# A change to a kernel

A Trainium2 kernel in raw Bass. Each change is traced through the code before it is run; then its result is given, and at the end why.

## The inputs

From the reference program:

~~~python
D_MODEL = 1024
BATCH = 1
SEQ = 512
DEPTH = 2
GRID_W = 64
CTX_LEN = 256
QBLK = 128
ROPE_THETA = 10000.0
EPS = 1e-6
POOL_GROUPS = 4
POOL_CH = 64
POOL_DIM = POOL_GROUPS * POOL_CH
POOL_WINDOWS = (2, 4, 8, 16)
HEAD_DIM = 64
GQA_HEADS = 12
GQA_KV_HEADS = 4
GQA_GROUP = GQA_HEADS // GQA_KV_HEADS
GQA_Q_DIM = GQA_HEADS * HEAD_DIM
GQA_KV_DIM = GQA_KV_HEADS * HEAD_DIM
L0_IN = POOL_DIM + GQA_Q_DIM + 2 * GQA_KV_DIM
L0_MIX = POOL_DIM + GQA_Q_DIM
MLA_HEADS = 8
MLA_NOPE = 64
MLA_ROPE = 32
MLA_QK = MLA_NOPE + MLA_ROPE
MLA_V = 64
MLA_Q_LORA = 384
MLA_KV_LORA = 256
NA_HEADS = 8
NA_HEAD_DIM = 64
NA_DIM = NA_HEADS * NA_HEAD_DIM
NA_ROWS = 8
NA_COLS = 16
L1_IN = MLA_Q_LORA + MLA_KV_LORA + MLA_ROPE + 3 * NA_DIM
L1_MIX = MLA_HEADS * MLA_V + NA_DIM
FFN_DIM = -(-8 * D_MODEL // (3 * 256)) * 256
DEPTH_2 = 1
N_HEADS = D_MODEL // HEAD_DIM
N_MOBA = N_HEADS // 4
N_FOX = (N_HEADS - N_MOBA) // 2
N_DIL = N_HEADS - N_MOBA - N_FOX
N_ALIBI = N_MOBA + N_DIL
def setup_inputs(seed=0):
    out = dict(first_inputs(seed))
    for name, value in second_inputs(seed + 1).items():
        if name != "x":
            out[name + "_2"] = value
    return out
def setup_inputs(seed=0):
    import zlib
    import numpy as np
    out = dict(_drawn_inputs(seed))
    spreads = {}
    factors = {'l0_norm_mix': 3.039,
     'l0_pool_scale': 3.076,
     'l0_q_gain': 8.0,
     'l0_k_gain': 8.0,
     'l1_norm_mix': 6.691,
     'l1_mla_q_a_gain': 8.0,
     'l1_mla_kv_a_gain': 4.081,
     'l1_mla_q_gain': 8.0,
     'l1_mla_k_gain': 8.0,
     'l1_na_q_gain': 8.0,
     'l1_na_k_gain': 8.0,
     'l1_na_rpb': 8.0,
     'attn_norm_2': 2.983,
     'q_gain_2': 6.324,
     'k_gain_2': 6.273,
     'out_gain_2': 37.494,
     'mlp_norm_2': 10.606}
    for name, (base, spread) in spreads.items():
        noise = np.random.default_rng([zlib.crc32(name.encode()), seed]).standard_normal(out[name].shape)
        drawn = base * np.exp(spread * noise) if base else spread * noise
        out[name] = jnp.asarray(drawn.astype(out[name].dtype))
    for name, factor in factors.items():
        out[name] = (out[name] * factor).astype(out[name].dtype)
    return out
~~~

## The kernel

This version passes the check below. Parts that the changes do not touch are left out, as marked.

~~~python
from contextlib import ExitStack
import numpy as np
import concourse.bass as bass
from concourse import mybir
ALU = mybir.AluOpType
ACT = mybir.ActivationFunctionType
F32 = mybir.dt.float32
F32R = mybir.dt.float32r
AX_X = mybir.AxisListType.X
P = 128
D = 1024
KD = D // P
TX, TC = 512, 256
T = TX + TC
# ... lines 15 to 29 left out
RING = 4
X_ONLY = ((0, TX),)
X_CTX = ((0, TX), (TX, TC))
def shape_tables():
# ... lines 34 to 62 left out
    for g, w in enumerate(POOL_W):
        for lo_t, n in ((0, TX), (TX, TC)):
            t = np.arange(n)
            cnt = np.clip(t - w // 2 + w, 0, n) - np.clip(t - w // 2, 0, n)
# ... lines 67 to 88 left out
FFN_CHUNKS = split_width(FFN // P, 8)
FFN_CHUNKS0 = [(0, 2)] + [(2 + f0, nf) for f0, nf in split_width(FFN // P - 2, 4)]
SLOTS = {0: 4, 1: 4}
LOW_WORDS = T + 2 * TX + 2 * T + 5 * T
LOW_AT = (4096, 5632, 4864, 6400, 0, 1792, 2560, 3328)
FF2_CHUNKS = split_width(FF2 // P, 8)
def build(nc, A, out):
    with ExitStack() as ctx:
# ... lines 97 to 106 left out
        raw = sb("raw", [P, RING, KD, P])
# ... lines 108 to 118 left out
        low_plain = nc.alloc_sbuf_tensor_at("low_plain", [P, LOW_WORDS], F32, offset=at_low)
# ... lines 120 to 145 left out
        def part(base, at, *dims):
            n = int(np.prod(dims))
            v = base[:, at:at + n]
            if len(dims) == 1:
                return v
            return v.rearrange("p (a b) -> p a b", a=dims[0])
# ... lines 152 to 233 left out
        landed = [sem(f"landed{i}") for i in range(RING)]
        raw_free = [sem(f"raw_free{i}") for i in range(RING)]
# ... lines 236 to 240 left out
        plan = {}
        cnt = {"r": 0, "u": 0, "g": 0, "a": 0, "p": 0, "pair": 0, "w4": None}
# ... lines 243 to 249 left out
        ring_total = []
        unit_ring = []
        def use_ring(n_dmas=1):
            r = cnt["r"]
            cnt["r"] += 1
            before = ring_total[r - RING] if r >= RING else 0
            ring_total.append(before + 16 * n_dmas)
            return r
        def plan_unit(key, split=True, n_dmas=1, r=None):
            if r is None:
                r = use_ring(n_dmas)
            u = None
            if split:
                u = cnt["u"]
                cnt["u"] += 1
                unit_ring.append(r)
            plan[key] = (u, r, cnt["g"])
            cnt["g"] += 1
        def plan_aux(key, group=None):
            if group is None:
                group = cnt["g"]
                cnt["g"] += 1
            plan[key] = (cnt["a"], group)
# ... lines 273 to 283 stand in the diff
            plan_aux(("xin", m))
        for i in (1, 2):
            for q in range(4):
                plan["ada", 0, i, q] = (None, None, cnt["g"])
            cnt["g"] += 1
            if i == 1:
# ... lines 290 to 299 left out
        def plan_hosted_norm(n):
            early, late = HOSTED[n]
# ... lines 302 to 310 left out
        def plan_inputs(st, units, vts, sums, two=(), ada=(), deferred=None, rings=()):
            seq = []
            open_group = None
            early = None
            for n in range(len(units) + 2):
                if n < len(units):
                    plan_unit((st, "U", n), True, 2 if n in two else 1, rings[n] if n < len(rings) else early)
                    early = None
# ... lines 319 to 329 left out
                elif n < len(ada) and ada[n]:
                    early = use_ring(2 if n + 1 in two else 1)
# ... lines 332 to 347 left out
        at = 0
        for name, n in (("c", 8), ("c_ctx", 8), ("an2", 8), ("mn2", 8), ("pscale", 2), ("qa", 3), ("kva", 2),
                        ("og2", 8), ("q2", 8), ("k2", 8), ("q0", 1), ("k0", 1), ("nq", 1), ("nk", 1),
# ... lines 351 to 359 left out
        for i in range(2):
            S0[i] = item(i, k0T[:, i], vc("k0"), T, blk64, rope=True)
        for t, n in enumerate(L0_Q):
            a = 6 * (t // 3) + t % 3
            L0_COLS[n] = [(256 + HD * a, HD), (256 + HD * (a + 3), HD)]
            S0[n] = item(2 + t, q0T[:, t], vc("q0"), T, blk64, rope=True)
# ... lines 366 to 374 stand in the diff
        plan_aux(("pool", 0))
        plan_aux(("pool", 1))
        def plan_square(key, ada=()):
            early = None
            n_dmas = 5 if key == ("wout", 0) else 1
            for m in range(KD):
                plan_unit(key + (m,), n_dmas=n_dmas, r=early)
                early = None
# ... lines 383 to 389 stand in the diff
        def plan_section(l, c, first, tiles):
            sec = dict(l=l, c=c, first=first, pairs=tiles // 2, p0=cnt["p"], pair0=cnt["pair"], u=cnt["u"],
                       base=2 * wslot(cnt["u"]), g=cnt["g"], sets=[], tiles=CHUNKS[l][c][0],
                       opening=not any(("sec", l, i) in plan for i in range(c)))
            for i in range(sec["pairs"]):
                for kind in ("gate", "up"):
                    sec["sets"].append(dict(kind=kind, p=cnt["p"], pair=cnt["pair"], tile=first + 2 * i,
                                            before=cnt["w4"], r=(use_ring(), use_ring())))
                    cnt["w4"] = sec["sets"][-1]["r"][0]
                    cnt["p"] += 1
                cnt["pair"] += 1
            if SLOTS[l] == 4 and 7 * len(sec["sets"]) % 4:
                flips.append(cnt["u"])
# ... lines 403 to 415 left out
        FAST = (0, 1)
        CHUNKS = {0: FFN_CHUNKS0 if 0 in FAST else FFN_CHUNKS, 1: FFN_CHUNKS}
# ... lines 418 to 593 left out
        PA1 = take_plain(Pairs("att1", latent_units(), 4, 1, 1, T, X_ONLY))
# ... lines 595 to 599 left out
        for n in range(PA3.n + 9):
# ... lines 601 to 614 left out
            if 3 <= n < PA3.n + 3:
                PA3.take(("pv", n - 3))
        PH = {}
        def stage_sems(st, *names):
            for n in names:
                PH[st, n] = sem(f"{st}_{n}")
        stage_sems("set", "means", "inv", "xact", "gain", "rest", "xnorm", "cload", "ones", "staged", "cond", "tables", "zero", "rows", "cols", "xload", "padrow", "pad", "poolw", "poolz",
                   "silu", "b", "icnt", "band", "steps", "mats", "cszero", "mod", "halves", "tri")
        stage_sems("staged", *[f"{i}{q}" for i in (1, 2, 3) for q in range(4)])
        stage_sems("in0", "pooling", "pooled", "pooly", "pooldone")
        stage_sems("in1", "kr")
        stage_sems("in2", "fg", "cum", "evac", "gate")
        stage_sems("norm5", "inv")
        stage_sems("latent", "hi", "lo")
# ... lines 629 to 634 stand in the diff
            for i, name in enumerate(names):
                s = sem(name)
                total = 0
                for st, counts in stages:
                    PH[st, name.split("_")[-1]] = s
                    BASE[st, name.split("_")[-1]] = total
                    total += counts[i]
        def input_counts(sums, vts):
            n = len(sums)
            stops = sum(1 for it in sums.values() if it["stop"])
            ropes = sum(1 for it in sums.values() if it["rope"])
# ... lines 646 to 649 left out
        shared_sems(("pair_scores", "pair_max", "pair_prob", "pair_turned", "pair_pta", "pair_ptd", "pair_pv", "pair_ofree",
                     "pair_rs", "pair_rst", "pair_rsm", "pair_rb", "pair_nrm", "pair_hi", "pair_lo"),
                    [(C.st, (C.n, 2 * C.n, 2 * C.n, len(C.by), C.n_act, C.n_dve, C.n, len(C.use), C.tiles, C.tiles, C.tiles)
                      + (C.tiles * len(C.spread),) * 2 + n_split) for C, n_split in ((PA0, (12, 12)), (PA1, (0, 0)), (PA2, (4, 4)), (PA3, (8, 8)))])
        stage_sems("att3", "slope", "foxtab", "cumrow", "foxrow", "rowfree", "square", "added", "gsum", "gcopy", "gstd",
                   "gdiag", "gspread", "scaled", "gated", "slopetab")
        shared_sems(("res_x", "res_sq", "res_ssq"), [("res0", (4, 0, 0))] + [(f"res{i}", (KD,) * 3) for i in range(1, 6)])
        shared_sems(("norm_std", "norm_diag", "norm_tmp", "norm_hi", "norm_h"), [(f"norm{i}", (1, 1, KD, KD, KD)) for i in range(6)])
        shared_sems(("ffn_act", "ffn_prod", "ffn_hi", "ffn_lo"),
                    [(f"ffn{i}", ((2 if i in FAST else n // P),) * 2 + (n // P,) * 2)
                     for i, n in enumerate((FFN, FFN, FF2))])
        stage_sems("fast", "sum", "hi", "lop", "lod", "done", "copy", "out", "silu", "hid", "full", "tsum", "thi", "tlo")
        flat_scr = scr[:].rearrange("p a b -> p (a b)")
        W1, W2, W4 = (part(flat_scr, 3072 + 512 * i, 4, P) for i in range(3))
# ... lines 664 to 669 stand in the diff
            if s >= 4:
                return part(low, LOW_AT[7] + (0 if w is whi else 3 * 512) + 512 * (s - 4), 4, P)
            return w[:, s // 2, 4 * (s % 2):4 * (s % 2) + 4, :]
        def slot_of(sec, i):
            i -= 7 * sec["p0"]
            if SLOTS[sec["l"]] == 7:
                return i % 7 if i % 7 >= 4 else (sec["base"] + i % 7) % 4
            return (sec["base"] + i) % 4
        def blocks(st):
            r1, r2 = (raw[:, r % RING] for r in st["r"])
# ... lines 680 to 704 left out
        def t_sum(l, a, half):
            return low_pair(low_plain, half, *T_AT[a]) if l == 0 else full_pair(1, half, *T_AT[a])
# ... lines 707 to 709 left out
            hi, lo, k = T_ROWS[a]
            k += 2 * half
            return hi[:, k:k + 2, TX:T], lo[:, k:k + 2, TX:T]
        def t_piece(l, a, j):
            return tuple(v[:, j % 2] for v in t_pieces(l, a, j // 2))
        def when(what, count):
# ... lines 716 to 721 stand in the diff
                return raw_free[r % RING], r // RING + 1
            return unit_done, u + 1 + 4 * j
        def auxiliary(key):
            return aux_done, plan[key][0] + 1
        def group_of(key):
            return plan[key][-1]
# ... lines 728 to 731 left out
        def ps(key, n=T, rows=P):
# ... lines 733 to 735 left out
        def _(sp):
# ... lines 737 to 740 left out
            def load_ada(l, i, q):
                w = A[f"l{l}_ada_w"].rearrange("(k p) n -> p k n", p=P)
                r = plan["ada", l, i, q][1]
                if r >= RING:
                    sp.wait_ge(raw_free[r % RING], r // RING)
                sp.dma_start(raw[:, r % RING].rearrange("p (a b) c -> p a (b c)", a=2),
                             w[:, 2 * q:2 * q + 2, 512 * i:512 * i + 512]).then_inc(landed[r % RING], 16)
            with nc.allow_non_contiguous_dma(reason="small vectors"):
# ... lines 749 to 751 left out
                sp.dma_start(ident, A["mats"][:, 0]).then_inc(PH["set", "cond"], 16)
                sp.wait_ge(*when(("set", "zero"), 1))
                for key, src in (("c", two("c", P)), ("c_ctx", rows_of("c_ctx"))):
                    sp.dma_start(vrow[VC[key]:VC[key] + KD, 1, :], src).then_inc(PH["set", "cond"], 16)
                for q in range(RING):
                    load_ada(0, 0, q)
                sp.dma_start(ones_d, A["mats"][:, 1]).then_inc(PH["set", "ones"], 16)
# ... lines 759 to 761 left out
                for name in ("l0_ada_b", "l0_norm_mix", "l0_norm_ffn", "l1_ada_b", "l1_norm_mix", "l1_norm_ffn"):
                    n = A[name].shape[0] // P
                    sp.dma_start(vrow[at:at + n, 0, :], rows_of(name)).then_inc(PH["set", "rows"], 16)
                    at += n
                for key, src in (("an2", two("attn_norm_2", P)),
# ... lines 767 to 772 left out
                    sp.dma_start(vrow[VC[key]:VC[key] + n, 1, :], src).then_inc(PH["set", "rows"], 16)
                for key, name in (("q0", "l0_q_gain"), ("k0", "l0_k_gain"), ("nq", "l1_na_q_gain"), ("nk", "l1_na_k_gain")):
                    for i in range(2):
                        sp.dma_start(vrow[VC[key]:VC[key] + 1, 1, HD * i:HD * i + HD],
                                     A[name].rearrange("(a p) -> a p", a=1)).then_inc(PH["set", "rows"], 16)
                for key, name in (("mq", "l1_mla_q_gain"), ("mk", "l1_mla_k_gain")):
                    sp.dma_start(vrow[VC[key]:VC[key] + 1, 1, 0:HD],
                                 A[name].rearrange("(a p) -> a p", a=1)[:, 0:HD]).then_inc(PH["set", "rows"], 16)
                for q in range(4):
                    load_staged(2, q)
            def columns(name):
                return A[name].rearrange("(k p) n -> p k n", p=P)
            def load(r, blocks, j=0, rows=KD):
                if r >= RING:
                    sp.wait_ge(raw_free[r % RING], r // RING + j)
                at = 0
                for src, width in blocks:
                    ins = sp.dma_start(raw[:, r % RING, 0:rows, at:at + width], src)
                    ins.then_inc(landed[r % RING], 16)
# ... lines 792 to 798 stand in the diff
                    if n == 0 or n > len(ada_groups) or ada_groups[n - 1] in (None, LAST_GAIN):
                        load(plan[st, "U", n][1], [(w[:, :, c:c + m], m) for c, m in cols[n]])
                    if n < len(hosted):
                        ada(*hosted[n])
                    if st == "in0" and n == 1:
                        for q in range(4):
                            load_staged(3, q)
                        sp.dma_start(mats[:, 2:6], A["mats"][:, 2:6]).then_inc(PH["set", "mats"], 16)
                    if n < len(ada_groups) and ada_groups[n] not in (None, LAST_GAIN):
                        load(plan[st, "U", n + 1][1], [(w[:, :, c:c + m], m) for c, m in cols[n + 1]])
                        ada(*ada_groups[n])
            def square_with_ada(key, w, rows, ada_groups):
                def tile(m):
                    if key == ("wout", 0):
                        paired_rows(m)
# ... lines 814 to 822 stand in the diff
                r = plan["wout", 0, m][1]
                cols = slice(P * m, P * m + P)
                heads = A["l0_w_out"][POOL_ROWS:, :].rearrange("(g h j p) n -> h p g j n", g=2, h=2, j=3)
                if r >= RING:
                    sp.wait_ge(raw_free[r % RING], r // RING)
                sp.dma_start(raw[:, r % RING, 0:2, :], columns("l0_w_out")[:, 0:2, cols]).then_inc(landed[r % RING], 16)
                for h in range(2):
                    for g in range(2):
                        sp.dma_start(raw[HD * h:HD * h + HD, r % RING, 2 + 3 * g:5 + 3 * g, :],
                                     heads[h][:, g, :, cols]).then_inc(landed[r % RING], 16)
            def relative_rows(t):
                with nc.allow_non_contiguous_dma(reason="small table"):
                    for head in (2 * t, 2 * t + 1):
                        for r in range(TX // GRID):
                            src = bass.AP(pad_dram.tensor, (head * 15 + 7 - r) * 47, [[1, 16], [47, 8], [1, 32]])
                            sp.dma_start(rpb_rows[16 * r:16 * r + 16, head % 4].rearrange("p (a b) -> p a b", a=8),
# ... lines 839 to 864 left out
            def ffn(l, ups, down, chunks):
                for c, (f0, nf) in enumerate(chunks):
                    per = 4 // len(ups)
                    hosted = HOSTED[1 + 2 * l] if c == 0 and l < 2 else ()
                    done = 1 if hosted else 0
# ... lines 870 to 875 left out
                    r0 = plan["up", l, c, 4 * done][1]
                    with sp.Fori(0, nf // per - done) as j:
                        for b in range(4):
                            w = ups[b % len(ups)]
                            m = f0 + per * done + b // len(ups)
                            load(r0 + b, [(w[:, :, bass.ds((j * per + m) * P, P)], P)], j)
                    if l == 0 and c == len(chunks) - 1:
                        square_with_ada(("down", l, c), down[:, f0:f0 + nf], nf, ADA_DOWN0)
                        continue
                    r0 = plan["down", l, c, 0][1]
                    with sp.Fori(0, 2) as j:
                        for b in range(4):
                            load(r0 + b, [(down[:, f0:f0 + nf, bass.ds((j * 4 + b) * P, P)], P)], j, rows=nf)
# ... lines 889 to 894 stand in the diff
            inputs("in1", "l1_w_in", L1_COLS, hosted=HOSTED[2])
            for i, (w, width) in enumerate(((wq[:, 0], 768), (wq[:, 1], 768), (wq[:, 2], 768), (wkv[:, 0], 1024))):
                r = LATW[i]
# ... lines 898 to 908 stand in the diff
            square_matrix("w_out_2", 2)
            up2 = A["w_up_2"].rearrange("a (k p) n -> p (a k) n", p=P)
            down2 = A["w_down_2"].rearrange("a (k p) n -> p (a k) n", p=P)
            ffn(2, [up2], down2, FF2_CHUNKS)
            for t in range(4):
                sp.wait_ge(*when(("fin", "copy"), t + 1))
                sp.dma_start(out[0, P * t:P * t + P, :], ostage[:, t, :]).then_inc(PH["fin", "out"], 16)
            sp.wait_ge(*when(("fin", "out"), 64))
        @block.gpsimd
        def _(pool):
# ... lines 919 to 923 left out
            with nc.allow_non_contiguous_dma(reason="small table"):
                pool.dma_start(zrow[0:NAH * 15, :], A["l1_na_rpb"].rearrange("h r c -> (h r) c")).then_inc(PH["set", "padrow"], 16)
# ... lines 926 to 930 left out
            def lower(u, j=0):
                r = unit_ring[u]
                kh = half_tiles(u)
                for half, k in enumerate((0, kh)):
# ... lines 935 to 937 left out
                    ins.then_inc(raw_free[r % RING] if half else lo_half, 1)
# ... lines 939 to 947 left out
            def fast_lowers(sec):
                for st in sec["sets"]:
                    p = st["p"]
                    a11, a12, a21, a22 = blocks(st)
                    for q, src in ((0, a11), (1, a12), (6, a22)):
                        s = slot_of(sec, 7 * p + q)
                        pool.wait_ge(PH["fast", "hi"], 7 * p + q + 1)
                        if q == 6:
                            pool.wait_ge(PH["fast", "lod"], 3 * p + 3)
                        ins = pool.tensor_tensor(half_slot(wlo, s), src, half_slot(whi, s).bitcast(F32), ALU.subtract)
                        if q == 6:
                            ins.then_inc(raw_free[st["r"][1] % RING], 1)
                        else:
                            ins.then_inc(PH["fast", "lop"], 1)
# ... lines 962 to 985 left out
            def local_tables():
                for t in range(4):
                    for h in range(2):
                        slot = (2 * t + h) % 4
                        if t < 2:
                            if h == 0:
                                pool.wait_ge(*when(("att1", "scores"), 4 * (t + 1)))
# ... lines 993 to 1121 left out
        def _(act):
            n_split = cnt["u"]
            def upper(u, j=0):
                r = unit_ring[u]
                act.wait_ge(landed[r % RING], ring_total[r] + 16 * j)
# ... lines 1127 to 1135 left out
            def fast_upper(sec, i):
# ... lines 1137 to 1139 left out
                if q == 0:
                    r = st["r"][0]
                    act.wait_ge(landed[r % RING], ring_total[r])
                elif 2 <= q <= 5:
                    act.wait_ge(PH["fast", "sum"], 4 * p + (2, 1, 3, 4)[q - 2])
                act.activation(half_slot(whi, slot_of(sec, i)), (a11, a12, W2, W1, a21, W4, a22)[q],
                               ACT.Copy).then_inc(PH["fast", "hi"], 1)
            def fast_next(sec, i):
# ... lines 1148 to 1150 left out
                elif i < end + 4:
                    u, half = sec["u"] + (i - end) // 2, (i - end) % 2
                    if half == 0:
                        r = unit_ring[u]
                        act.wait_ge(landed[r % RING], ring_total[r])
                    upper_half(u, half)
            def fast_section(sec):
                l, n = sec["l"], FAST_N[sec["l"]]
                h, s1, mid, sg, hid = fast_parts(n)
                done, out = PH["fast", "done"], PH["fast", "out"]
                def hidden_tiles(st, i):
                    act.wait_ge(PH["fast", "hid"], 2 * st["pair"] + 2)
# ... lines 1163 to 1166 left out
                for at, st in enumerate(sec["sets"]):
                    p = st["p"]
                    b1 = banks(sec, st)[0]
                    for q in range(7):
                        act.wait_ge(done, 7 * p + q + 1)
                        if q == 0:
# ... lines 1173 to 1176 left out
                            act.activation(s1, b1, ACT.Copy).then_inc(PH["fast", "copy"], 1)
                        fast_next(sec, 7 * p + q + SLOTS[l])
                        if st["kind"] == "up" and q == 0:
                            act.wait_ge(out, 4 * (p - 1) + 4)
                            act.activation(sg, sg, ACT.Silu).then_inc(PH["fast", "silu"], 1)
# ... lines 1182 to 1185 left out
            def fast_operands(l, half):
                for at, a in enumerate(T_ORDER):
                    act.wait_ge(PH["fast", "tsum"], T_BEFORE[l] + 4 * half + (4 if l == 0 else at + 1))
                    act.activation(t_pieces(l, a, half)[0], t_sum(l, a, half), ACT.Copy).then_inc(PH["fast", "thi"], 1)
            def fast_ffn(l, chunks, ranges, last_i):
# ... lines 1191 to 1194 left out
                for c, (f0, nf) in enumerate(chunks):
# ... lines 1196 to 1215 left out
                    for m in range(KD):
                        act.wait_ge(*product_of(("down", l, c, m)))
# ... lines 1218 to 1238 left out
            def ada(l, i):
                act.wait_ge(*product_of(("ada", l, i, 3)))
                turn = ADA_ORDER.index((l, i))
                if turn >= 2:
                    act.wait_ge(*auxiliary(("adaT",) + ADA_ORDER[turn - 2]))
# ... lines 1244 to 1257 left out
            def norm(i, ranges, shift, second=None):
# ... lines 1259 to 1271 left out
                for k in range(KD):
# ... lines 1273 to 1278 left out
                    if l in FAST:
                        ins.then_inc(PH["fast", "full"], 1)
                        act.wait_ge(PH["fast", "full"], T_BEFORE[l] + k + 1)
# ... lines 1282 to 1364 left out
            def turned_copy(C, n, g):
# ... lines 1366 to 1370 left out
                if n >= 2:
                    act.wait_ge(*when((C.st, "pv"), n - 1))
# ... lines 1373 to 1395 left out
            def latent_rows():
# ... lines 1397 to 1400 left out
                for n in range(LAT + 2):
                    key = ("lat", "rows", n)
                    latent = n < LAT_Q
                    if n < LAT:
                        act.wait_ge(*auxiliary(key))
                        for r in LATW[0:3] if n == LAT_Q - 1 else LATW[3:] if n == LAT - 1 else ():
                            act.sem_inc(raw_free[r % RING], 1)
# ... lines 1408 to 1441 left out
            def local_attention():
                C = PA2
                for n in range(C.n + 5):
                    turned_copy(C, n - 2, 0)
                    exponentials(C, n)
                    if n in LATENT_SPLIT:
                        t = LATENT_SPLIT[n]
                        act.wait_ge(*when(("att1", "nrm"), t + 1))
# ... lines 1450 to 1456 left out
            def causal_attention():
                C = PA3
                done = 0
                for n in range(C.n + 10):
# ... lines 1461 to 1481 left out
                    for gi in group_end(at) if at is not None else ():
                        a, b, w = GROUPS3[gi]
                        for m in range(a, b):
                            t = ORDER3[m]
                            if t in FOX_TILES:
                                act.wait_ge(*when(("att3", "gated"), FOX_TILES.index(t) + 1))
# ... lines 1488 to 1500 left out
            def ffn(l, chunks, ranges, last_i):
# ... lines 1502 to 1504 left out
                for c, (f0, nf) in enumerate(chunks):
                    key0 = ("up", l, c, 0)
                    u0 = plan[key0][0]
                    if c:
                        act.wait_ge(unit_done, plan["down", l, c - 1, KD - 1][0] + 1)
# ... lines 1510 to 1555 left out
                    for m in range(KD):
                        act.wait_ge(*product_of(("down", l, c, m)))
# ... lines 1558 to 1567 left out
            act.dma_start(xtok[:, 0:4, :], A["x"].rearrange("a (t p) d -> p (a t) d", p=P)).then_inc(PH["set", "xload"], 16)
            act.dma_start(xtok[:, 4:6, :], A["ctx"].rearrange("a (t p) d -> p (a t) d", p=P)).then_inc(PH["set", "cload"], 16)
# ... lines 1570 to 1596 left out
            act.dma_start(halves[0:12], A["mats"][0:12, 6]).then_inc(PH["set", "halves"], 16)
# ... lines 1598 to 1613 left out
            with nc.allow_non_contiguous_dma(reason="small vectors"):
                act.dma_start(rope[:], A["rope"][:, 0:2]).then_inc(PH["set", "tables"], 16)
                act.dma_start(dT, A["icnt"]).then_inc(PH["set", "icnt"], 16)
                act.dma_start(bfox[:], A["b_forget_2"].rearrange("a b -> b a")).then_inc(PH["set", "b"], 16)
                act.wait_ge(*when(("set", "poolz"), 1))
                for g in range(4):
                    o = HD * (g % 2)
                    act.dma_start(poolw[o:o + HD, g // 2, o:o + HD], A["l0_pool_w"][g]).then_inc(PH["set", "poolw"], 16)
# ... lines 1622 to 1639 left out
            act.dma_start(rope[:, 0, 0:256], A["tokrope"]).then_inc(PH["lat", "cos"], 16)
            for i, name in enumerate(("l1_mla_q_gain", "l1_mla_k_gain")):
                act.dma_start(rgain[i], bass.AP(A[name].tensor, HD, [[0, P], [1, MROPE]])).then_inc(PH["lat", "gain"], 16)
# ... lines 1643 to 1651 left out
            act.dma_start(namask, A["namask"].rearrange("p a b -> p (a b)")).then_inc(PH["att2", "mask"], 16)
# ... lines 1653 to 1657 left out
            act.dma_start(band12[:], A["band"][:, 1:3, 0:TX]).then_inc(PH["set", "band"], 16)
# ... lines 1659 to 1677 left out
            act.dma_start(band0, A["band"][:, 0, 0:TX]).then_inc(PH["set", "tri"], 16)
            act.dma_start(sel[0:N_FOX], A["sel"]).then_inc(PH["set", "tri"], 16)
            act.dma_start(tri, A["band"][:, 3, 3 * P:4 * P]).then_inc(PH["set", "tri"], 16)
# ... lines 1681 to 1684 left out
        def _(pe):
# ... lines 1686 to 1688 left out
            def unit(key, rhi, rlo, ranges, k_tiles=KD, j=0, h_ready=None, between={}, order=None):
# ... lines 1690 to 1694 left out
                for at, k in enumerate(order):
                    if max(order[0:at + 1]) >= half_tiles(u) and (at == 0 or max(order[0:at]) < half_tiles(u)):
                        pe.wait_ge(raw_free[r % RING], r // RING + 1 + j)
# ... lines 1698 to 1708 left out
            def first_units(keys, ranges_of, h_ready, rhs=(hhi, hlo), order=range(KD), after=0, between={}):
# ... lines 1710 to 1715 left out
                for at, i in steps:
                    k, (u, _, g) = order[at], plan[keys[i]]
                    if at == 0 and max(order[0:KD // 2]) >= 4 or at == 4:
                        pe.wait_ge(raw_free[plan[keys[i]][1] % RING], plan[keys[i]][1] // RING + 1)
# ... lines 1720 to 1724 left out
                        pe.matmul(o, wlo[:, wslot(u), k], rhs[0][:, k, t0:t0 + w], start=False, stop=False)
                        mm = pe.matmul(o, whi[:, wslot(u), k], rhs[0][:, k, t0:t0 + w], start=False, stop=at == KD - 1)
                    if at == KD - 1:
                        mm.then_inc(unit_done, 1)
                    if i == len(keys) - 1 and at in between:
                        between[at]()
# ... lines 1731 to 1745 stand in the diff
                for q in range(4):
                    pe.wait_ge(PH["staged", f"{i}{q}"], 16)
                    for k in range(2):
                        cg = 2 * (q % 2) + k
                        mm = pe.matmul(G[g % 4][32 * cg:32 * cg + 32, 0:512], cs[:, 2 * q + k, :], staged(i, q)[:, k],
                                       start=q < 2, stop=q >= 2)
                mm.then_inc(PH["set", "staged"], 1)
            def ada_turn(l, i):
                a, g = plan["adaT", l, i]
                turn = ADA_ORDER.index((l, i))
# ... lines 1756 to 1761 left out
            def latent_rows():
                for r in LATW:
                    pe.wait_ge(landed[r % RING], ring_total[r])
# ... lines 1765 to 1831 left out
            def inputs(st, sums, vts, rhs, n_units, ranges_of, h_ready=None, deferred=None):
                vs = sorted(vts)
                for op, n in plan[st, "seq"]:
# ... lines 1835 to 1838 left out
                    if op == "U":
# ... lines 1840 to 1842 left out
                        elif n == 0:
                            late = {0: lambda: ada_staged(3), 1: lambda: ada_turn(*LAST_GAIN)} if st == "in0" else {}
# ... lines 1845 to 1916 left out
            def pair_values(C, m):
# ... lines 1918 to 1930 left out
                mm.then_inc(PH[C.st, "pv"], 1)
# ... lines 1932 to 2019 left out
            def fast_section(sec):
                n = FAST_N[sec["l"]]
                h = n // 2
                done, out = PH["fast", "done"], PH["fast", "out"]
# ... lines 2024 to 2028 left out
                for at, st in enumerate(sec["sets"]):
# ... lines 2030 to 2032 left out
                    for q in range(7):
                        s = slot_of(sec, 7 * p + q)
                        if 2 <= q <= 4:
                            pe.wait_ge(PH["fast", "lod"], 3 * p + q - 1)
                        elif q >= 5:
                            r = st["r"][q - 5]
                            pe.wait_ge(raw_free[r % RING], r // RING + 1)
                        else:
                            pe.wait_ge(PH["fast", "lop"], 2 * p + q + 1)
                        if at == 0 and q in (0, 1, 3, 5):
                            take_group(sec["g"] + (q + 1) // 2)
                        elif q == 0 and at >= 2:
                            pe.wait_ge(PH["fast", "copy"], p - 1)
                        elif at and q in (1, 3, 5):
                            pe.wait_ge(out, 4 * (p - 1) + {1: 1, 3: 3, 5: 4}[q])
                        for j in range(4):
                            if at == 0 and sec["opening"] and q == 2 and j % 2 == 0:
                                pe.wait_ge(PH["fast", "tlo"], T_BEFORE[sec["l"]] + 2 * j + 4)
# ... lines 2051 to 2054 left out
                        mm.then_inc(done, 1)
            def fast_ffn(l, chunks, ranges, h_ready):
                for c, (f0, nf) in enumerate(chunks):
# ... lines 2058 to 2063 left out
                    if sets_of(l, c):
                        fast_section(plan["sec", l, c])
                        p = sets_of(l, c)[-1]["p"]
                        pe.wait_ge(PH["fast", "copy"], p + 1)
                    down_pair(l, c, nf, f0, ranges, p)
                    groups = ADA_DOWN0 if l == 0 and c == len(chunks) - 1 else ()
                    for b in range(1, KD):
                        if b > 1:
                            if p is not None and b < 4:
                                pe.wait_ge(PH["fast", "out"], 4 * p + b + 1)
                            unit(("down", l, c, b), ahi, alo, ranges, k_tiles=nf)
# ... lines 2075 to 2078 left out
            def down_pair(l, c, nf, f0, ranges, p):
                for ks in (range(max(nf - 2, 1)), range(max(nf - 2, 1), nf)):
                    for b in range(2):
                        u, r, g = plan["down", l, c, b]
                        for k in ks:
                            if k == 0:
                                pe.wait_ge(lo_half, u + 1)
                                if p is not None and b:
                                    pe.wait_ge(PH["fast", "out"], 4 * p + 1)
                                take_group(g)
                            if k == half_tiles(u):
                                pe.wait_ge(raw_free[r % RING], r // RING + 1)
# ... lines 2091 to 2099 left out
            def ffn(l, chunks, ranges, h_ready):
                per = 4 if l == 2 else 2
                tiles = 0
                for c, (f0, nf) in enumerate(chunks):
# ... lines 2104 to 2114 left out
                    done = 1 if c == 0 else 0
# ... lines 2116 to 2124 left out
                        unit(("down", l, c, b), ahi, alo, ranges, k_tiles=nf, h_ready=first if b == 0 else None)
                    for b in range(4, 8):
                        unit(("down", l, c, b), ahi, alo, ranges, k_tiles=nf)
# ... lines 2128 to 2192 left out
            pe.wait_ge(*when(("att1", "ofree"), len(PA1.use)))
# ... lines 2194 to 2221 left out
        def _(dve):
# ... lines 2223 to 2256 left out
            def norm(i, ranges, gain, shift):
# ... lines 2258 to 2272 left out
                for k in range(KD + 1):
                    if k < KD:
                        if k >= 2:
                            dve.wait_ge(*when((f"norm{i}", "h"), k - 1))
                        if k >= 2 and l in FAST:
                            dve.wait_ge(PH["fast", "full"], T_BEFORE[l] + k - 1)
# ... lines 2279 to 2311 left out
            def inputs(st, sums, vts, n_units, vdst, extra=None, ada_groups=(), evacuate={}):
                vs = sorted(vts)
                done = rotated = 0
                for n in range(1, n_units + 2):
# ... lines 2316 to 2323 left out
                    if n - 1 in sums and sums[n - 1]["stop"]:
                        it, key = sums[n - 1], (st, "S", n - 1)
                        w = it["n"]
                        dve.wait_ge(*when((st, "std"), done + 1))
# ... lines 2328 to 2383 left out
            def pair_copies(C, n):
                if 0 <= n < C.n and len(C.groups[n]) > 1:
# ... lines 2386 to 2388 left out
                    if n >= 2:
                        dve.wait_ge(*when((C.st, "pv"), n - 1))
# ... lines 2391 to 2393 left out
                if 0 <= m < C.n:
                    dve.wait_ge(*when((C.st, "pv"), m + 1))
                    dve.tensor_copy(C.units[m]["out"], C.bank(("pv", m))[:, 0:P]).then_inc(PH[C.st, "ofree"], 1)
# ... lines 2397 to 2473 left out
            def plain_output(C, t, out_at, o, sums):
                dve.wait_ge(*when((C.st, "rb"), t + 1))
                dve.wait_ge(*when((C.st, "ofree"), C.use["pv", 4 * t + 3] + 1))
# ... lines 2477 to 2504 left out
            def causal_attention():
                C = PA3
                slopes = 0
                for n in range(C.n + 10):
                    if n < C.n and n % 4 == 0:
                        at = n // 4
                        t = ORDER3[at]
                        if t in FOX_TILES:
                            dve.wait_ge(*when(("att3", "foxtab"), 2 * FOX_TILES.index(t) + 2))
# ... lines 2514 to 2528 left out
                    if at is not None:
                        dve.wait_ge(*when(("att3", "rb"), at + 1))
                        dve.wait_ge(*when(("att3", "ofree"), C.use["pv", 4 * at + 3] + 1))
# ... lines 2532 to 2612 left out
            def fast_sum(st, which):
                p = st["p"]
                a11, a12, a21, a22 = blocks(st)
                done = PH["fast", "sum"]
                if which == 0:
                    if p:
                        dve.wait_ge(PH["fast", "lod"], 3 * p - 1)
                    r = st["r"][1]
                    dve.wait_ge(landed[r % RING], ring_total[r])
# ... lines 2622 to 2667 left out
            def fast_section(sec):
                l, n = sec["l"], FAST_N[sec["l"]]
                h, s1, mid, sg, hid = fast_parts(n)
                done, out, mult = PH["fast", "done"], PH["fast", "out"], PH["fast", "hid"]
# ... lines 2672 to 2731 left out
                    dve.tensor_tensor(lo, t_sum(l, a, half), hi.bitcast(F32), ALU.subtract).then_inc(PH["fast", "tlo"], 1)
# ... lines 2733 to 2763 left out
                        residual_tiles(lambda m: ("down", l, c, m), last_i, ranges, gate, ADA_DOWN0 if l == 0 else ())
# ... lines 2765 to 2821 left out
                        residual_tiles(lambda m: ("down", l, c, m), last_i, ranges, gate, ADA_DOWN0 if l == 0 else ())
# ... lines 2823 to 2974 left out
    return sum(1 for it in sums.values() if it["stop"] and it["s"] < s)
def exact_before(sums, s):
    return sum(1 for it in sums.values() if it["exact"] and it["s"] < s)
# ... lines 2978 to 3001 left out
~~~

## The check

Each version is built for the chip and then run in the instruction-level simulator with its race detector on. The run must end, and the outputs must be finite and agree with the reference within bounds. A version can fail by a data race, a semaphore race, a deadlock, NaN or inf, wrong values, a read of memory that it has not written, or a refusal by the build. The simulator fills memory that was never written with NaN and refuses most reads of bytes that still belong to an earlier tile.

## Change 1, to the kernel above

~~~diff
--- before.py
+++ after.py
@@ -273,11 +273,17 @@
             cnt["a"] += 1
             return group
         def plan_ada(l, i):
+            if (l, i) in STAGED:
+                for q in range(4):
+                    plan["ada", l, i, q] = (None, None, cnt["g"])
+                cnt["g"] += 1
+                return
             for q in range(4):
                 plan_unit(("ada", l, i, q), split=False)
                 if q:
                     cnt["g"] -= 1
                     plan["ada", l, i, q] = plan["ada", l, i, q][:2] + (cnt["g"] - 1,)
+        STAGED = [(1, 9), (1, 5), (1, 11)]
         plan_aux("cond")
         plan_ada(0, 0)
         for m in range(4):
@@ -366,9 +372,9 @@
         LAST_GAIN = (0, 3)
         ADA_IN0 = [LAST_GAIN, None] + [(0, 4 + i) for i in range(6)]
         ADA_WOUT0 = [(1, i) for i in (0, 1, 2, 3, 6, 7, 8)]
-        ADA_DOWN0 = [None, (1, 9)]
+        ADA_DOWN0 = [None] * 4 + [(1, 9)]
         HOSTED = {1: ((0, 10), (0, 11)), 2: ((1, 4), (1, 5)), 3: ((1, 10), (1, 11))}
-        ADA_ORDER = [(0, i) for i in range(10)] + ADA_WOUT0 + list(HOSTED[1]) + ADA_DOWN0[1:]
+        ADA_ORDER = [(0, i) for i in range(10)] + ADA_WOUT0 + list(HOSTED[1]) + ADA_DOWN0[4:]
         ADA_ORDER += list(HOSTED[2]) + list(HOSTED[3])
         plan_inputs("in0", L0_COLS, L0_V, S0, two=L0_Q, ada=ADA_IN0)
         IN0_END = cnt["g"]
@@ -383,7 +389,8 @@
                 if 0 < m <= len(ada) and ada[m - 1]:
                     plan_aux(("adaT",) + ada[m - 1])
                 if m < len(ada) and ada[m]:
-                    early = use_ring(n_dmas)
+                    if ada[m] not in STAGED:
+                        early = use_ring(n_dmas)
                     plan_ada(*ada[m])
         def plan_wout(l):
             plan_square(("wout", l), ADA_WOUT0 if l == 0 else ())
@@ -629,6 +636,7 @@
         stage_sems("in1", "sqlo")
         stage_sems("lat", "wkv", "cos", "gain", "table", "krsq", "step", "square", "ss", "std", "tok", "vcopy")
         stage_sems("att2", "rpb0", "rpb1", "mask", "table")
+        stage_sems("late", "q0", "q1", "q2", "q3", "done")
         stage_sems("fin", "x", "copy", "out")
         BASE = {}
         def shared_sems(names, stages):
@@ -664,6 +672,8 @@
         def fast_parts(n):
             h = n // 2
             return h, flat_scr[:, 0:h], part(flat_scr, 2304, 2, h), part(flat_scr, 4608, 4, h), part(flat_scr, 768, 4, h)
+        def late_block(q):
+            return part(low_plain, 3328 + 1024 * q if q < 3 else 1792, 2, 512)
         def sets_of(l, c):
             return plan["sec", l, c]["sets"] if ("sec", l, c) in plan else []
         def half_slot(w, s):
@@ -716,6 +726,8 @@
             return PH[what], count + BASE.get(what, 0)
         def product_of(key, j=0):
             u, r, _ = plan[key]
+            if key[1:3] in STAGED:
+                return PH["late", "done"], STAGED.index(key[1:3]) + 1
             if r is None:
                 return PH["set", "staged"], key[2]
             if u is None:
@@ -792,7 +804,18 @@
                     at += width
             def ada(l, i):
                 for q in range(4):
-                    load_ada(l, i, q)
+                    if (l, i) not in STAGED:
+                        load_ada(l, i, q)
+            def load_late(at, blocks):
+                l, i = STAGED[at]
+                w = A[f"l{l}_ada_w"].rearrange("(k p) n -> p k n", p=P)
+                if at == 0:
+                    sp.wait_ge(PH["fast", "done"], 7 * sum(len(sets_of(0, c)) for c in range(len(CHUNKS[0]))))
+                else:
+                    sp.wait_ge(*when(("late", "done"), at))
+                for q in blocks:
+                    sp.dma_start(late_block(q),
+                                 w[:, 2 * q:2 * q + 2, 512 * i:512 * i + 512]).then_inc(PH["late", f"q{q}"], 16)
             def inputs(st, name, cols, ada_groups=(), hosted=()):
                 w = columns(name) if len(A[name].shape) == 2 else A[name].rearrange("a (k p) n -> p (a k) n", p=P)
                 for n in range(len(cols)):
@@ -814,9 +837,11 @@
                         return
                     load(plan[key + (m,)][1], [(w[:, :, P * m:P * m + P], P)], rows=rows)
                 for m in range(KD):
-                    if not (0 < m <= len(ada_groups) and ada_groups[m - 1]):
+                    if not (0 < m <= len(ada_groups) and ada_groups[m - 1] and ada_groups[m - 1] not in STAGED):
                         tile(m)
-                    if m < len(ada_groups) and ada_groups[m]:
+                    if key[0] == "down" and m == 3:
+                        load_late(0, range(4))
+                    if m < len(ada_groups) and ada_groups[m] and ada_groups[m] not in STAGED:
                         tile(m + 1)
                         ada(*ada_groups[m])
             def paired_rows(m):
@@ -889,6 +914,7 @@
             inputs("in0", "l0_w_in", L0_COLS, ADA_IN0)
             square_with_ada(("wout", 0), columns("l0_w_out"), KD, ADA_WOUT0)
             fast_ffn(0, [columns("l0_ffn_w_gate"), columns("l0_ffn_w_up")], columns("l0_ffn_w_down"), CHUNKS[0])
+            load_late(1, range(4))
             wq, wkv = columns("l1_mla_w_uq"), columns("l1_mla_w_ukv")
             sp.wait_ge(*when(("in0", "rotated"), 8))
             sp.dma_start(wkv1, wkv[:, 1, :]).then_inc(PH["lat", "wkv"], 16)
@@ -898,11 +924,14 @@
                 sp.wait_ge(raw_free[r % RING], r // RING)
                 sp.dma_start(raw[:, r % RING].rearrange("p a b -> p (a b)")[:, 0:width],
                              w).then_inc(landed[r % RING], 16)
+            load_late(2, range(3))
             relative_rows(0)
             relative_rows(1)
             for t in (2, 3):
                 sp.wait_ge(*when(("att2", "table"), 2 * (t - 1)))
                 relative_rows(t)
+            sp.wait_ge(*when(("att1", "pv"), PA1.n))
+            load_late(2, range(3, 4))
             square_matrix("l1_w_out", 1)
             fast_ffn(1, [columns("l1_ffn_w_gate"), columns("l1_ffn_w_up")], columns("l1_ffn_w_down"), CHUNKS[1])
             inputs("in2", "w_in_2", B2_COLS)
@@ -1731,15 +1760,23 @@
             def ada(l, i):
                 g = plan["ada", l, i, 0][2]
                 take_group(g)
+                at = STAGED.index((l, i)) if (l, i) in STAGED else None
                 for q in range(4):
-                    r = plan["ada", l, i, q][1]
-                    pe.wait_ge(landed[r % RING], ring_total[r])
-                    w = raw[:, r % RING].rearrange("p (a b) c -> p a (b c)", a=2)
+                    if at is not None:
+                        pe.wait_ge(PH["late", f"q{q}"], 16 * (at + 1))
+                        w = late_block(q)
+                    else:
+                        r = plan["ada", l, i, q][1]
+                        pe.wait_ge(landed[r % RING], ring_total[r])
+                        w = raw[:, r % RING].rearrange("p (a b) c -> p a (b c)", a=2)
                     for k in range(2):
                         cg = 2 * (q % 2) + k
                         mm = pe.matmul(G[g % 4][32 * cg:32 * cg + 32, 0:512], cs[:, 2 * q + k, :], w[:, k],
                                        start=q < 2, stop=q >= 2)
-                    mm.then_inc(raw_free[r % RING], 1)
+                    if at is None:
+                        mm.then_inc(raw_free[r % RING], 1)
+                    elif q == 3:
+                        mm.then_inc(PH["late", "done"], 1)
             def ada_staged(i):
                 g = plan["ada", 0, i, 0][2]
                 take_group(g)
~~~

### Trace

1. The hunks in order.
 - Planning: `plan_ada` gets an early return for `STAGED = [(1, 9), (1, 5), (1, 11)]`. Those keys get `(None, None, g)` and no ring slot.
 - `ADA_DOWN0` moves (1, 9) from index 1 to index 4. `ADA_ORDER` slices from 4.
 - `plan_square` takes no early ring for a staged ada.
 - Five semaphores are added: `late_q0` to `late_q3` and `late_done`.
 - `late_block(q)` gives views of `low_plain`.
 - `product_of` gets a test on `key[1:3]`.
 - SP: `ada` skips staged loads and `load_late` is added. It is called at tile 3 of the last layer-0 down chunk, after `fast_ffn(0)`, after the LATW loads, and after the att1 values.
 - PE: `ada` reads `late_block` and increments `late_done` once per staged ada.

2. Group count. Before the change, the four `plan_unit` calls with three decrements advanced `cnt["g"]` by one in total, and all four keys held the same g. The new branch stores g four times and adds one, so bank rotation through `G[g % 4]` keeps its step. `cnt["u"]` was untouched by `split=False` and stays untouched.

3. Does ring order on SP still match the plan for down 0? The trips by m:
 - m=0..3: `ada[m]` is None, so each tile takes one ring and SP runs `tile(m)`.
 - m=4: the unit takes a ring, and the staged ada takes none. SP runs `tile(4)`.
 - m=5: `early` is None, so `plan_unit` calls `use_ring`. On SP, `ada_groups[4]` is in STAGED, so the `not (...)` is true and `tile(5)` runs.
 - m=6 and m=7: plain.
 The orders agree. At m=5, `plan_aux(("adaT", 1, 9))` is planned because `0 < 5 <= 5`. The PE lines that pick groups in this loop (2075 to 2078) are left out.

4. `ADA_ORDER`: `ADA_DOWN0[4:]` is `[(1, 9)]`, the same list as `[None, (1, 9)][1:]`. Turns are unchanged.

5. Bounds of `late_block`. `LOW_WORDS` = 768 + 1024 + 1536 + 3840 = 7168.
 - q=0 covers 3328..4352, q=1 covers 4352..5376, and q=2 covers 5376..6400.
 - q=3 covers 1792..2816.
 All lie inside the tensor and none overlap. The extra weight slots in `low` at `LOW_AT[7]` need s >= 4. `SLOTS` is 4 for both layers, so `slot_of` gives 0 to 3 and those bytes are not weight slots. No new SBUF is allocated. The operand is 512 fp32 columns, one bank, as before.

6. First load: can it overwrite sums still in use? The t sums of layer 0 live in `low_plain` through `low_pair`. SP waits for `fast_done` >= 7 × the number of layer-0 sets, which is the last product of the last set. Those products need the high and low pieces, and `fast_operands` and the `tlo` subtract made those from the sums. PE waits on `tlo` at the opening. So those readers are finished before the DMA. Other tenants of these words in layer 0 are on lines left out.

7. Semaphore counts of the late blocks.
 - Load 0 brings each q to 16. PE waits for 16 × 1, and `late_done` becomes 1 at q == 3.
 - Load 1 waits for done >= 1, giving q = 32.
 - Load 2 waits for done >= 2, giving q = 48. Its block 3 is issued later, and that semaphore also goes 32 to 48.
 Each semaphore has only one DMA in flight, so the Trainium skill's DMA warning about two transfers sharing one semaphore does not bite. PE completes matmuls in program order, so the increment on the last matmul covers all four blocks.

8. Is there a cycle? `load_late(0)` waits for up products whose loads SP issued earlier. `load_late(1)` follows all down tiles of layer 0, and PE reaches (1, 9) during them. `load_late(2)` follows all in1 loads and LATW, and (1, 5) is hosted by norm 2, ahead of in1. Its last block waits for att1 pv, for which SP owes only loads already issued. No cycle appears in the printed lines. Whether the in1 outputs occupy 3328..6400 or 1792..2816 during these windows is decided by lines left out.

9. `product_of`, new test: `if key[1:3] in STAGED: return PH["late", "done"], STAGED.index(key[1:3]) + 1`. It does not look at `key[0]`. Which keys match?
 - ("ada", 1, 9, 3), ("ada", 1, 5, 3) and ("ada", 1, 11, 3) give 1, 2 and 3, as intended.
 - ("down", l, c, m) gives (l, c). FFN is 2816, or 22 tiles, cut to widths of at most 8. For layer 1 that is a handful of chunks, so c does not reach 5 if the cut is into the expected 3. No match.
 - ("in1", "U", n) gives ("U", n), no match.
 - ("wout", l, m): `plan_square` makes keys `key + (m,)` from ("wout", l), so they have three fields. ("wout", 1, 5)[1:3] is (1, 5), which is in STAGED at index 1. It matches.

10. Consequence for output tile 5 of the layer-1 output projection. Before, `product_of(("wout", 1, 5))` fell through to `return unit_done, u + 1 + 4 * j`, the completion of that unit. Now it returns (`late_done`, 2). That count was reached when PE finished ada (1, 5) in norm 2, ahead of in1. SP also needed it before `load_late(2, ...)`, ahead of `square_matrix("l1_w_out", 1)`. So the wait passes at once.

11. Does anything else order the reader behind unit 5? The neighbouring wait for m=4 is on `unit_done` = u4 + 1. PE posts that before the matmuls of unit 5 have finished. The next real wait, for m=6, comes after the read of tile 5. PE's own wait for the bank orders PE behind old readers, not the new reader behind PE. The engine's queue order does not order it against PE. A reader of tile 5 can therefore read the bank while TensorE accumulates into it, which the PSUM page of the Trainium skill calls a bank collision, and which is an unordered read after write.

12. Is `product_of` used for the wout tiles? The printed uses are `act.wait_ge(*product_of(("down", l, c, m)))` and `residual_tiles(lambda m: ("down", l, c, m), ...)`. The latter takes a key function, which suits ("wout", l, m) equally, and `res1` to `res5` have KD tiles each, wout included. The body of `residual_tiles` is left out, so this link is inferred from its signature. No printed line offers another wait for wout tiles.

13. Ranking. The strongest fault is the tile-5 read of layer 1's output projection. Its wait is satisfied long before, so it is unordered on every schedule if that reader uses `product_of`. A second, weaker risk is another tenant of the late blocks in `low_plain`, undecidable from the printed lines; it could also be a race. The forecast is a data race on the PSUM group of ("wout", 1, 5).

Verdict before the run: it fails with a data race (chance of passing: 14 in 100).

### Result

The version failed with a data race.

~~~text
PsumBankConflict: PSUM bank conflict (core 0): DVE READ(G3) and the earlier PE WRITE(G3) both use PSUM bank 6, partitions 0-31, and nothing orders them: the earlier instruction is PE instruction #6882 and engine DVE is only synchronized with PE instructions through #6872.
Prior Instruction I-15248 :  PE Matmult out=[dt.float32@G3_set:[[1024, 128], [1, 512]]] in=[dt.float32r@big_a_set+8704:[[12288, 128], [1, 512]], dt.float32r@whi_set+1408:[[2048, 128], [1, 128]]] start_tensor_calc=False stop_tensor_calc=False tile_size=(128, 128) tile_position=(0, 0) 
Current Instruction I-23811 : DVE TensorScalarPtr wait:S[late_done]>=2 out=[dt.float32@xT_set+3840:[[6144, 128], [1, 512]]] in=[dt.float32@G3_set:[[1024, 128], [1, 512]], dt.float32@mod_set+138:[[192, 128], [1, 1]], dt.float32@xT_set+3840:[[6144, 128], [1, 512]]] op0=AluOpType.mult reverse0=False op1=AluOpType.add reverse1=False apply_transpose=False is_tensor_scalar_addr=False is_scalar_tensor_tensor=True is_tensor_tensor_scan=False negate_second_output=False  update:S[res_x]++1
~~~

## Trying a fix

Steps 9 to 11 found this. The DVE read of G3, bank 6, waits only for `late_done` >= 2, the count of ada (1, 5); its xT offset 3840 = 5 × 768 is tile 5. A repair must confine `product_of`'s staged test to "ada" keys.

~~~diff
--- before.py
+++ after.py
@@ -727,5 +727,5 @@
         def product_of(key, j=0):
             u, r, _ = plan[key]
-            if key[1:3] in STAGED:
+            if key[0] == "ada" and key[1:3] in STAGED:
                 return PH["late", "done"], STAGED.index(key[1:3]) + 1
             if r is None:
~~~

With the patch ("wout", 1, 5) reaches `return unit_done, u + 1 + 4 * j`, so the reader waits for its own unit; the three ada keys keep `late_done`. No count or space changes. The other printed membership tests take ada pairs only. What the fault may have hidden comes later: (1, 11) in layer 1's feed-forward part, whose blocks in `low_plain` may meet another tenant on left-out lines. A pass is the likelier end. Chance of passing: 79 in 100.

The patched version passed the check.

The pass confirms that the staged test was the fault and shows no second one behind it under the simulator; the patched version was not run on a chip. The patch cures: tile 5 waits for its own unit again, and no order is added beyond that. Nothing of the change is given up, since the late blocks, their loads and `late_done` all stay.

## Why change 1 failed

The deciding rule, that TensorE and VectorE may not touch one bank and quadrant at once, is in the message and on the Trainium skill's PSUM page. Before the change, tile 5 fell through to `return unit_done, u + 1 + 4 * j`, which protected the read. That page gives `PSUM_COLLISION` and mostly wrong read data, and an early read would also take an unfinished sum. The fault can therefore give wrong results on a chip too (not run).

The trace in hindsight. Steps 9 to 11 decided it: the key match on `("wout", 1, 5)`, the stale count of 2, and no other wait behind unit 5.

Step 12 is false in one list: "The printed uses are `act.wait_ge(*product_of(("down", l, c, m)))` and `residual_tiles(lambda m: ("down", l, c, m), ...)`". `act.wait_ge(*product_of(("ada", l, i, 3)))` is printed too, and `residual_tiles` is only shown receiving a key function. The step's link from wout tiles to `product_of` rested on a left-out body. The message settles it with `wait:S[late_done]>=2` and `update:S[res_x]++1`.

The second doubt, other tenants of `low_plain` (steps 6, 8 and 13), rested on left-out lines. The patched version keeps `late_block` and passed, so the check finds no such fault there.

To carry over. When a shared lookup gains a special case tested on a slice of its key, enumerate every key family that reaches it, with real indices, and check that each still gets a wait that cannot pass before its own producer has finished.
